# A change to a kernel

A Trainium2 kernel in raw Bass. Each change is traced through the code before it is run; then its result is given, and at the end why.

## The inputs

From the reference program:

~~~python
D_MODEL = 1024
BATCH = 1
SEQ = 256
DEPTH = 2
N_HEADS = 16
N_KV_HEADS = 4
HEAD_DIM = D_MODEL // N_HEADS
GROUP = N_HEADS // N_KV_HEADS
QKV_DIM = (N_HEADS + 2 * N_KV_HEADS) * HEAD_DIM
ROT_DIM = HEAD_DIM // 4
ROPE_THETA = 500000.0
MOBA_BLOCK = 256
MOBA_TOPK = 3
MOBA_QCHUNK = 16
SWA_WINDOW = 128
D_FF = 3584
N_EXPERTS = 8
TOP_K = 2
PLE_DIM = 256
LN_EPS = 1e-5
N_EVEN = (DEPTH + 1) // 2
N_ODD = DEPTH // 2
DN_HEADS = 4
DN_HEAD_DIM = 128
DN_WIDTH = DN_HEADS * DN_HEAD_DIM
DN_CONV = 4
DN_CHUNK = 64
SWA_HEADS = 8
SWA_HEAD_DIM = 64
SWA_WIDTH = SWA_HEADS * SWA_HEAD_DIM
DILATED_CONFIGS = ((128, 1), (512, 4), (2048, 16))
ATTN_BLOCK = 128
ROPE_DIM = SWA_HEAD_DIM // 4
D_MIX = DN_WIDTH + SWA_WIDTH
IN_SPLITS = (3 * DN_WIDTH, DN_WIDTH, DN_HEADS, DN_HEADS, SWA_WIDTH, SWA_WIDTH, SWA_WIDTH)
IN_WIDTH = sum(IN_SPLITS)
D_FF_2 = 2816
FFN_CONV = 3
NORM_EPS = 1e-6
_drawn_inputs = setup_inputs
def setup_inputs(seed=0):
    out = dict(first_inputs(seed))
    for name, value in second_inputs(seed + 1).items():
        if name != "x":
            out[name + "_2"] = value
    return out
def setup_inputs(seed=0):
    import zlib
    import numpy as np
    out = dict(_drawn_inputs(seed))
    spreads = {}
    factors = {'sinks': 5.671, 'post_ffn_norm_2': 3.32}
    for name, (base, spread) in spreads.items():
        noise = np.random.default_rng([zlib.crc32(name.encode()), seed]).standard_normal(out[name].shape)
        drawn = base * np.exp(spread * noise) if base else spread * noise
        out[name] = __import__('jax').numpy.asarray(drawn.astype(out[name].dtype))
    for name, factor in factors.items():
        out[name] = (out[name] * factor).astype(out[name].dtype)
    return out
~~~

## The kernel

This version passes the check below. Parts that the changes do not touch are left out, as marked.

~~~python
from contextlib import ExitStack
import numpy as np
import concourse.bass as bass
from concourse import mybir
F32R = mybir.dt.float32r
F32 = mybir.dt.float32
I32 = mybir.dt.int32
ALU = mybir.AluOpType
ACT = mybir.ActivationFunctionType
AXX = mybir.AxisListType.X
P = 128
S = 256
NT = S // P
DM = 1024
# ... lines 15 to 19 left out
NE = 8
# ... lines 21 to 23 left out
SPLIT = 3
# ... lines 25 to 60 left out
def constants():
    p = np.arange(P)[:, None]
    f = np.arange(P)[None, :]
    parts = {}
# ... lines 65 to 67 left out
    parts["before"] = (p < f)
    parts["fold"] = (p < 16) & (p % 8 == np.arange(8)[None, :])
    parts["iota"] = np.broadcast_to(np.arange(S)[None, :], (P, S))
# ... lines 71 to 76 stand in the diff
    ang = np.arange(S, dtype=np.float32)[:, None] * inv2[None, :]
    tab = ang.reshape(NT, P, 8).transpose(1, 0, 2).reshape(P, NT * 8).astype(np.float64)
    parts["cos2"] = np.cos(tab)
# ... lines 80 to 82 left out
    at, cols, n = {}, [], 0
    for name, a in parts.items():
        a = np.asarray(a, dtype=np.float32)
        at[name] = (n, a.shape[1])
        n += a.shape[1]
        cols.append(a)
    return np.ascontiguousarray(np.concatenate(cols, axis=1)), at
# ... lines 90 to 92 left out
class Events:
# ... lines 94 to 96 left out
    def new(self, name, step=1):
        return Event(self, name, step)
# ... lines 99 to 106 left out
        ev = self.events
        for event, n in ev.marked.items():
            ev.plan.per[event.name] = n
            event.n += (NE - 1) * n
        ev.turn = ev.marked = None
class Event:
    counts = False
    def __init__(self, events, name, step):
        self.ev, self.name, self.step, self.n = events, events.tag + name, step, 0
# ... lines 116 to 119 left out
    def mark(self, *key):
        self.n += self.step or 1
        if self.ev.marked is not None:
            self.ev.marked[self] = self.ev.marked.get(self, 0) + (self.step or 1)
            self.ev.plan.in_loop.add((self.name, key))
        self.ev.plan.value[self.name, key] = self.n
        return self.sem, self.step
    def at(self, *key):
        value = self.ev.plan.value
        v = value[self.name, key] if self.ev.plan.counted else value.get((self.name, key), 1)
        if self.counts:
            self.ev.seen = max(self.ev.seen, v + (self.ev.turn is None and (self.name, key) in self.ev.plan.in_loop)
                               * (NE - 1) * self.ev.plan.per.get(self.name, 0))
        if self.ev.turn is not None:
            return self.sem, v + self._turns()
        if (self.name, key) in self.ev.plan.in_loop:
            v += (NE - 1) * self.ev.plan.per.get(self.name, 0)
        return self.sem, v
    def last(self):
        return self.sem, self.n + self._turns()
    def first(self):
# ... lines 141 to 153 left out
    def mark(self, *key):
        use = 1
        for before, n in self.ev.plan.opens.get(self.name, ()):
            if before < self.ev.seen:
                use = max(use, n)
        self.ev.plan.value[self.name, key] = use
        if self.ev.marked is not None:
            self.ev.plan.in_loop.add((self.name, key))
        return self.sem, 1
def build_program(nc, A, plan, debug=None):
    cst_np, cst_at = constants()
    NC = cst_np.shape[1]
    with ExitStack() as ctx:
        def sb(name, shape, dt=F32):
            return ctx.enter_context(nc.sbuf_tensor(name, shape, dt))
# ... lines 169 to 172 left out
        X = sb("X", [P, NT, DM])
        R = sb("R", [P, NT, DM])
# ... lines 175 to 224 left out
        local_qT, local_kT = [arena[:, a:a + 4 * S].rearrange("p (h n) -> p h n", n=S) for a in (1536, 4096)]
        local_tmp = arena[:, 1024:1536].rearrange("p (a b c) -> p a b c", a=4, b=16)
# ... lines 227 to 235 stand in the diff
        turned_in = carve(0, [("w", (4, 4, P))])["w"]
        junk = arena[:, 7680:9728].rearrange("p (t d) -> p t d", t=NT)
        moe_junk = arena[:, 768:2816].rearrange("p (t d) -> p t d", t=NT)
        pT = arena[:, 9728:10240].rearrange("p (c n) -> p c n", c=2)
        bank = [ctx.enter_context(nc.psum_tensor(f"bank{b}", [P, 512], F32)) for b in range(8)]
        def C(name, a=0, b=None):
            at, n = cst_at[name]
            return cst[:, at + a:at + (n if b is None else b)]
        ident, ones = C("ident"), C("ones")
        used = [0]
        def sm(*shape):
            n = int(np.prod(shape))
            ap = small[:, used[0]:used[0] + n]
            used[0] += n
            if len(shape) > 1:
                letters = "abcd"[:len(shape)]
                ap = ap.rearrange("p (" + " ".join(letters) + ") -> p " + " ".join(letters),
                                  **{c: s for c, s in zip(letters[1:], shape[1:])})
            return ap
# ... lines 255 to 257 left out
        sinks = sm(NHEAD)
        nmax, rsum, rden = sm(2, 2, 2), sm(2, 2, 2), sm(2, 2, 2)
        sums, nmean, ssd, sd, rstd = sm(NT, 2), sm(NT), sm(NT), sm(NT), sm(NT)
# ... lines 261 to 268 stand in the diff
        tick = sm(9)
        spare = sm(1)
        ba, beta, sp1, sp2, gl = sm(NT, 8), sm(NT, DN_H), sm(NT, DN_H), sm(NT, DN_H), sm(NT, DN_H)
# ... lines 272 to 274 left out
        alog, dtb = sm(2, DN_H), sm(2, DN_H)
        ngc, expg, kdsc, bexp = sm(NT, DN_H), sm(NT, DN_H), sm(DN_H), sm(DN_H)
        rn8 = sm(NT, DN_H)
# ... lines 278 to 283 stand in the diff
        wba_s = sb("wba_hi_lo", [P, 2, KC, 16], F32R)
        cw = sb("cw", [P, 2, 12, 4])
        fcw = sb("fcw", [P, 44, 4])
# ... lines 287 to 293 left out
            E.groups = Groups(ev, "groups", 1)
# ... lines 295 to 302 left out
        M = events("")
        V = events("ovf_")
# ... lines 305 to 310 stand in the diff
        vecs = [ev.new(f"vec_loaded{s}", 16) for s in range(VSLOTS)]
        vec_used = ev.new("vec_used")
        mask_in = ev.new("mask_loaded", 16)
# ... lines 314 to 321 left out
        stats, rooted, prenorm, hidden = ev.new("stats"), ev.new("rooted"), ev.new("prenorm"), ev.new("hidden")
        meaned, x_half = ev.new("meaned"), ev.new("x_half_ready")
        last_half = ev.new("last_half_ready")
# ... lines 325 to 332 stand in the diff
            return (4 if stage[1] == "mix" else 0) + 2 * t + g
        def turn_before(event, *key):
            sem, v = event.at(*key)
            return sem, v - plan.per.get(event.name, 0)
# ... lines 337 to 387 left out
        after = expert_base + NE * TURN
# ... lines 389 to 402 left out
        def index(key, base=None):
            return unit_at[key] if base is None else base + order.index(key)
        order = [k for k, _, _ in EXPERT]
        def unit(E, pe, key, base=None):
# ... lines 407 to 415 left out
        def split_hi(E, ac, i):
            src = wait_loaded(E, ac, i)
            back = i - SPLIT - (1 if any(i - SPLIT <= w < i for w in whole) else 0)
# ... lines 419 to 427 left out
        def ahead(E, split, eng, key, base=None):
# ... lines 429 to 445 left out
        def _(sp):
            def overflow_loads():
# ... lines 448 to 455 stand in the diff
                        with V.ev.loop(e):
                            sp.wait_ge(V.groups.sem, e * plan.per.get("ovf_groups", 0) + 1)
                            for j, (ekey, earr, eidx) in enumerate(EXPERT):
                                if j >= RAW:
                                    sp.wait_ge(*V.lo.at("unit", j - RAW))
# ... lines 461 to 467 stand in the diff
                    sp.wait_ge(*V.lo.at("again", SPLIT - 1))
            again = [(arr, idx) for key, arr, idx in stream_order() if arr and after <= unit_at[key] < after + RAW]
            def load_first():
                for n, (i, a, b) in enumerate(PIECES):
                    cols = slice(a % 4 * 512, (b - 1) % 4 * 512 + 512)
                    sp.dma_start(Rf[:, a * S:b * S], A["xT"][:, a:b, :].rearrange("p c n -> p (c n)")).then_inc(*first_x[n].mark())
# ... lines 474 to 477 left out
                sp.dma_start(raw[:, 2, 0:half], A["wu_qkv"][0, 0][:, 0:half]).then_inc(*first_w[-1].mark())
                sp.dma_start(raw[:, 2, half:UNIT], A["wu_qkv"][0, 0][:, half:UNIT]).then_inc(*M.loaded[2].mark())
            for key, arr, idx in stream_order():
                if key == ("experts",):
                    with sp.Fori(0, NE) as e:
                        with ev.loop(e):
# ... lines 484 to 490 stand in the diff
                                    sp.wait_ge(*xg_put.at("all"))
                                    sp.wait_ge(*turn_before(M.groups, "moe", "next", "ga", 1))
                                    sp.dma_start(moe["xt"], xg_next[e, 0:P, :]).then_inc(*xt_in.mark("next"))
                                sem, v = M.lo.at("unit", expert_base + (j - RAW) % TURN)
                                sp.wait_ge(sem, v - plan.per.get("lo_ready", 0) if j < RAW else v)
                                sp.dma_start(raw[:, i % RAW, :], A[earr][e, eidx[0], eidx[1]]) \
# ... lines 497 to 507 stand in the diff
                        load_first()
                    continue
                if i >= RAW:
# ... lines 511 to 513 left out
                    sp.wait_ge(*(reader(M, old) if old in whole else M.lo.at("unit", key_of(old))))
                src = A[arr][idx] if len(idx) > 1 else A[arr][idx[0]]
                sp.dma_start(raw[:, i % RAW, :], src).then_inc(*M.loaded[i % RAW].mark())
# ... lines 517 to 523 left out
        def _(gp):
# ... lines 525 to 547 left out
            def load_layer(L):
                gp.wait_ge(*params.last())
                load((fcw[:, :, :], A["fcw"][L - 2], ("fcw", L)), (onorm[:, :], A["onorm"][L - 2], ("onorm", L)))
            gp.wait_ge(*M.loaded[1].first())
            gp.dma_start(cst[:, :], A["cst"]).then_inc(*consts.mark())
            load((pos_i[:, :], A["positions"], ("pos",)), (sinks, A["sinks"], ("sinks",)))
            load_mask(0)
            gp.wait_ge(*params.last())
            load((X[:, :, :], A["x"].rearrange("(t p) d -> p t d", p=P), ("X",)),
                 (alog, A["alog"], ("alog",)), (dtb, A["dtb"], ("dtb",)), (wr[:, :, :], A["wr"], ("wr",)))
            load_vec(0)
            load_vec(1)
            for e in range(NE + 1):
# ... lines 561 to 566 stand in the diff
                for t in range(NT):
# ... lines 568 to 597 stand in the diff
                    gp.wait_ge(*M.free[2 + t].at("qkv", L, 1, t))
                    q = att["qn"][:, t, 8 * DH:16 * DH].rearrange("p (h d) -> p h d", d=DH)
# ... lines 600 to 605 left out
                    gp.wait_ge(*pool_products.last())
                    nc.gpsimd.tensor_tensor(x1, tm[0], tm[1], ALU.subtract).then_inc(*pool_products.mark())
                    nc.gpsimd.tensor_tensor(x2, tm[2], tm[3], ALU.add).then_inc(*pool_roped.mark(L, t))
                    gp.wait_ge(*pool_roped.at(L, t))
            for L in range(2):
                rope_late(L)
                gp.wait_ge(*M.free[1].at("sc", L, 15))
# ... lines 613 to 615 left out
                gp.wait_ge(*params.last())
                load((pT, A["pT"][L], ("pT", L)))
# ... lines 618 to 624 stand in the diff
            for L in (2, 3):
                gp.wait_ge(*inverse.at(L, LEVELS - 1, "LT", 1))
                load_mask(2)
                gp.wait_ge(*M.free[1].at("sc", L, 7))
                load_vec(2 * L + 4)
                load_vec(2 * L + 5)
                if L == 2:
                    load_mask(3)
                    gp.wait_ge(*x_ready.at(2, "ffn", 1))
# ... lines 634 to 641 left out
        def _(pe):
            def open_bank(E, b):
                before, n = E.free[b].opened(E.groups)
                if before:
                    pe.wait_ge(E.free[b].sem, n)
                return bank[b]
# ... lines 648 to 674 left out
            def idle_products(b, *widths):
                pe.wait_ge(M.free[b].sem, M.free[b].n)
                for n in widths:
                    nc.tensor.matmul(bank[b][:, 0:n], ident, cst[:, 0:n], start=True, stop=True)
# ... lines 679 to 683 left out
            def part(name, L, units, n, lhs, b0, i, t, chunks=range(4)):
# ... lines 685 to 692 left out
                last = (name, L, n, t) if i else ("unit",) + key
# ... lines 694 to 697 left out
            def first_parts():
                for n, (i, a, b) in enumerate(PIECES):
# ... lines 700 to 702 left out
                    for t in range(NT):
                        o = open_bank(M, 4 + t) if n == 0 else bank[4 + t]
                        for kc in range(a, b):
                            cols = slice((kc % 4) * 512, (kc % 4 + 1) * 512)
                            mm = mm3(o[:, :], [x[:, kc, t * P:(t + 1) * P] for x in xT], [w_hi[:, i, cols], w_lo[:, i, cols]],
                                     kc == 0, kc == KC - 1)
                        last = ("qkv", 0, 2, t) if i else ("unit",) + key
# ... lines 710 to 713 left out
            def third_part(t):
# ... lines 715 to 718 left out
                for kc in range(4):
                    if kc == 2:
                        unit(M, pe, key)
                    cols = slice(kc * 512, (kc + 1) * 512)
# ... lines 723 to 934 left out
            def router():
# ... lines 936 to 940 left out
                            tile_ready((1, "mix"), t, (kc // 4,))
# ... lines 942 to 951 left out
                nc.tensor.matmul(o[:, 0:NE], C("before"), memb[:, 0, :], start=True, stop=True)
                nc.tensor.matmul(o[:, NE:2 * NE], ones, memb[:, 0, :], start=True, stop=False)
                nc.tensor.matmul(o[:, NE:2 * NE], C("before"), memb[:, 1, :], start=False, stop=True)
                nc.tensor.matmul(o[:, 2 * NE:3 * NE], ones, memb[:, 0, :], start=True, stop=False)
                nc.tensor.matmul(o[:, 2 * NE:3 * NE], ones, memb[:, 1, :], start=False, stop=True) \
                    .then_inc(*M.groups.mark("ranks"))
                idle_products(7, 512, 128)
            def gather(E, tag, which):
                pe.wait_ge(*E.dve.at(tag, which, "sel"))
                for g in range(2):
                    o = open_bank(E, 2 + g)
                    for c in range(4):
                        for t in range(NT):
                            mm = nc.tensor.matmul(o[:, c * P:(c + 1) * P], X[:, t, (4 * g + c) * P:(4 * g + c + 1) * P],
                                                  moe["sel"][:, t, :], start=(t == 0), stop=(t == NT - 1))
                    mm.then_inc(*E.groups.mark(tag, which, "ga", g))
# ... lines 968 to 973 stand in the diff
                    o = open_bank(M, 2 + g)
                    for c in range(4):
                        mm = nc.tensor.transpose(o[:, c * P:(c + 1) * P], moe["xt"][:, (4 * g + c) * P:(4 * g + c + 1) * P], ident)
                    mm.then_inc(*M.groups.mark("moe", "next", "ga", g))
# ... lines 978 to 1169 left out
            def turn_outputs(L):
                for t in range(NT):
                    pe.wait_ge(*gated.at(L, t))
                    o = open_bank(M, t)
# ... lines 1174 to 1190 stand in the diff
                def ready(t):
                    return x_ready.at(L, "ffn", t)
                def gate(nb, i, t):
# ... lines 1194 to 1206 stand in the diff
                tile_ready(stage, 0, (1,))
                gate(0, 1, 0)
# ... lines 1209 to 1218 left out
            for L in range(2):
# ... lines 1220 to 1223 left out
                turn_tile((L, "mix"), 0, lambda t: x_ready.at(L, "mix", t))
                keep_warm(WARM_LN, 6)
                turn_tile((L, "mix"), 1, lambda t: x_ready.at(L, "mix", t), half=lambda t: x_half.at(L, "mix", t))
                idle_products(3, 256)
                if L == 0:
                    dense_ffn(0)
# ... lines 1230 to 1236 stand in the diff
                    with pe.Fori(0, NE) as e:
                        overflow_skip = pe.mark_branch_hint_location()
# ... lines 1239 to 1241 left out
                    with nc.body("pe_overflow", valid_engines=[mybir.EngineType.PE]):
# ... lines 1243 to 1245 left out
                        for h in range(2):
                            pe.wait_ge(*V.free[h].at("ovf", "ye", h))
                        pe.wait_ge(*V.lo.at("again", SPLIT - 1))
                        for i in range(after, after + RAW):
# ... lines 1250 to 1255 stand in the diff
                    turn_tile((L, which), t, lambda t: prenorm.at(L, which, t), True)
                def gate_part(i, t):
# ... lines 1258 to 1276 left out
        def _(ac):
# ... lines 1278 to 1302 left out
            def exps(L, p):
# ... lines 1304 to 1308 left out
                for e in range(2):
                    for q, (a, b, at) in enumerate(TILES):
                        cols = slice(at, at + b - a + (L == 1))
# ... lines 1312 to 1397 left out
            def half_squares(L, which, t, halves):
                wait_self()
                for name, th, nb, b, key in halves:
                    if th == t:
                        ac.wait_ge(*M.groups.at(name, L, *key))
                        nc.scalar.activation(junk[:, t, nb * 512:(nb + 1) * 512], bank[b][:, :], ACT.Square,
                                             accum_out=ss[:, t, nb:nb + 1]).then_inc(*M.act.mark("sq", L, which, nb, t))
# ... lines 1405 to 1467 left out
            def experts(E, tag, base):
# ... lines 1469 to 1496 left out
                for f in range(EXP_STEPS):
# ... lines 1498 to 1502 left out
                    if E is M and f == EXP_STEPS - 1:
                        gathered(E, tag, "next")
# ... lines 1505 to 1512 stand in the diff
                    ac.wait_ge(*M.groups.at("cv", L, j))
                    for m in range(2):
                        ins = nc.scalar.activation(dn["cv"][:, 2 * j + m, :], bank[b][:, m * S:(m + 1) * S], ACT.Identity,
                                                   scale=cw[:, L - 2, 2 * j + m, 3:4])
# ... lines 1517 to 1610 left out
            for n, (i, a, b) in enumerate(PIECES[:2]):
                cols = slice(a * 512, b * 512)
                ac.dma_start(raw[:, i, cols], A["wu_qkv"][0, 4 + i][:, cols]).then_inc(*first_w[n].mark())
            for n, (i, a, b) in enumerate(PIECES):
                cols = slice(a % 4 * 512, (b - 1) % 4 * 512 + 512)
# ... lines 1616 to 1635 left out
            for L in range(2):
# ... lines 1637 to 1661 left out
                else:
# ... lines 1663 to 1665 left out
                    nc.scalar.copy(moe["lgT"][0:NE, :], bank[0][0:NE, 0:S]).then_inc(*M.free[0].mark("router"))
                    for t in range(NT):
                        ac.wait_ge(*x_ready.at(L, "mix", t))
                        ins = nc.scalar.activation(R[:, t, :], X[:, t, :], ACT.Copy, scale=ALPHA)
                    ins.then_inc(*M.act.mark("scaled"))
                    ac.wait_ge(*decided.at("m"))
                    nc.scalar.activation(w2, w2, ACT.Exp).then_inc(*M.act.mark("w2"))
# ... lines 1673 to 1678 stand in the diff
                            experts(M, "moe", expert_base)
                    ac.wait_ge(*flag_done.at())
                    r = ac.value_load(flag_i[0:1, 0:1], min_val=0, max_val=1)
                    with ac.If(r > 0):
# ... lines 1683 to 1685 left out
                        ac.wait_ge(*V.groups.at("ovf", "dn", EXP_STEPS - 1))
                        for i in range(after, after + RAW):
                            ac.wait_ge(*V.loaded[i % RAW].at("again"))
# ... lines 1689 to 1750 left out
        def _(ve):
            V_ = nc.vector
            def sync(E=M):
                ve.wait_ge(*E.dve.last())
            def step(ins, E=M, *key):
                ins.then_inc(*E.dve.mark(*key))
            def chain(ins, E=M, *key):
                step(ins, E, *key)
                sync(E)
            def walk(*key):
                ahead(M, split_lo, ve, key)
            def rest_T(stage, L, t, parts=range(2)):
                for g in parts:
# ... lines 1764 to 1766 left out
                    cols = slice(t * P, (t + 1) * P)
# ... lines 1768 to 1779 left out
            def rope(L, blocks, h0, h1, cos, sin, tiles=range(NT)):
                n_h = h1 - h0
                for t in tiles:
# ... lines 1783 to 1794 left out
                    last = V_.tensor_tensor(x2, tm[2], tm[3], ALU.add)
                    if h0 == NHEAD:
# ... lines 1797 to 1799 left out
                        last = V_.tensor_copy(att["kd"][:, t, :, 1, :], k)
# ... lines 1801 to 1818 left out
            def normalise(L, p):
# ... lines 1820 to 1822 left out
                for q, (a, c, at) in enumerate(TILES):
                    pr = att["pr"][:, i, :, at:at + c - a]
                    ins = V_.tensor_tensor(pr, pr, rden[:, i, :, q:q + 1].to_broadcast([P, 2, c - a]), ALU.mult)
# ... lines 1826 to 1880 left out
            def tile_normed(L, which, v, t, halves=False):
# ... lines 1882 to 1885 left out
                ins = V_.scalar_tensor_tensor(X[:, t, :], R[:, t, :], nmean[:, t:t + 1], g, ALU.add, ALU.mult)
# ... lines 1887 to 1896 left out
            def post_products(L, which, v, t, halves):
                w = vec_row(v)
                for name, th, nb, b, key in halves:
# ... lines 1900 to 1904 left out
                    cols = slice(nb * 512, (nb + 1) * 512)
                    step(V_.tensor_tensor(R[:, t, cols], bank[b][:, :], w[:, cols], ALU.mult))
            def post_residual(L, which, t, halves):
                ve.wait_ge(*rooted.at(L, which, t))
                chain(V_.reciprocal(rstd[:, t:t + 1], sd[:, t:t + 1]))
                if (L, which) == (3, "ffn"):
                    for nb in range(2):
                        cols = slice(nb * 512, (nb + 1) * 512)
# ... lines 1913 to 1944 left out
            def dense_dve(L):
                n = FFN_STEPS[L]
                for s in range(n):
# ... lines 1948 to 1970 left out
                    for half, buf in enumerate((ffn["cbg"], ffn["cbv"])):
# ... lines 1972 to 1983 left out
                        for m in range(2):
                            c = half * 22 + 2 * s + m
                            ins = V_.scalar_tensor_tensor(buf[:, s % 2, m, 2:S], o[:, m, 0:S - 2], fcw[:, c, 0:1],
# ... lines 1987 to 2005 left out
            ranks = bank[6][:, 0:2 * NE].rearrange("p (a b) -> p a b", b=NE)
            def route():
# ... lines 2008 to 2018 left out
                V_.tensor_scalar(memb, place8, 1.5, None, ALU.is_lt).then_inc(*member.mark())
# ... lines 2020 to 2023 left out
                V_.tensor_tensor(w2, top2[:, :, 1], top2[:, :, 0], ALU.subtract).then_inc(*decided.mark("m"))
                ve.wait_ge(*decided.at("m"))
                ve.wait_ge(*member.at())
                ve.wait_ge(*M.groups.at("ranks"))
# ... lines 2028 to 2056 stand in the diff
                    step(V_.tensor_scalar(moe["sel"][:, t, :], C("iota", tile * P, (tile + 1) * P), pcol[:, t:t + 1], None,
# ... lines 2058 to 2063 stand in the diff
                                     xe[0][:, 4 * g:4 * g + 4, :].bitcast(F32), ALU.subtract) \
                        .then_inc(*E.free[2 + g].mark(tag, which, "xe", g))
            def experts(E, tag, base, e, tile):
# ... lines 2067 to 2069 left out
                    select(E, tag, "own", e, tile)
# ... lines 2071 to 2086 left out
                def rest_h(f):
                    ve.wait_ge(*E.groups.at(tag, "tr", f))
                    ve.wait_ge(*E.act.at(tag, "hTe", f))
                    V_.tensor_tensor(hTe[1][:, f % 2, :], bank[2 + f % 2][:, :], hTe[0][:, f % 2, :].bitcast(F32), ALU.subtract) \
                        .then_inc(*E.free[2 + f % 2].mark(tag, "hTe", f))
                hidden_of(0)
# ... lines 2093 to 2098 stand in the diff
                        walk("dn", f - 1, 1)
                    if E is M and f == EXP_STEPS - 1:
# ... lines 2101 to 2103 left out
            def delta(L):
                def conv(j, b):
                    ve.wait_ge(*M.groups.at("cv", L, j))
                    ve.wait_ge(*M.act.at("tap", L, j))
                    for tap in (2, 1, 0):
                        d = 3 - tap
                        for m in range(2):
                            c = 2 * j + m
                            ins = V_.scalar_tensor_tensor(dn["cv"][:, c, d:S], bank[b][:, m * S:m * S + S - d],
# ... lines 2113 to 2155 left out
                        V_.tensor_tensor(kdsc, gr[:, :, P - 1], ngc[:, 0, :], ALU.add).then_inc(*decay.mark(L, "last"))
# ... lines 2157 to 2279 left out
                for t in range(NT):
                    for h in range(DN_H):
                        o = dn["o"][:, t * DN_H + h, :]
                        ins = V_.scalar_tensor_tensor(o, o, rn8[:, t, h:h + 1], dn["z"][:, t, h * P:(h + 1) * P], ALU.mult, ALU.mult)
# ... lines 2284 to 2287 left out
            for n, (i, a, b) in enumerate(PIECES):
                cols = slice(a % 4 * 512, (b - 1) % 4 * 512 + 512)
# ... lines 2290 to 2314 left out
            def flat(a):
# ... lines 2316 to 2327 left out
            for L in range(2):
# ... lines 2329 to 2349 left out
                norm_tile(L, "mix", 4 * L, 0, take_wo)
                norm_tile(L, "mix", 4 * L, 1, take_wo, True)
# ... lines 2352 to 2364 left out
                else:
                    split_lo(M, ve, expert_base)
                    route()
                    select(M, "moe", "first", 0, 0)
                    rows_and_gates()
# ... lines 2370 to 2376 stand in the diff
                    ve.wait_ge(*M.free[1].at("moe", "ye", 1))
                    ve.wait_ge(*flag_done.at())
                    r = ve.value_load(flag_i[0:1, 0:1], min_val=0, max_val=1)
                    with ve.If(r > 0):
                        for n, event in enumerate(V.free + [V.groups]):
                            V_.memset(tick[:, n:n + 1], 0.0).then_inc(event.sem, 1)
# ... lines 2383 to 2385 left out
                        for i in range(SPLIT):
                            u = after + i
                            ve.wait_ge(*V.hi.at("again", i))
# ... lines 2389 to 2399 stand in the diff
                    half_sums(1, 1, take_rows)
                    tile_normed(L, "ffn", 4 * L + 2, 1)
                    rest_T((L, "ffn"), L, 1)
                def gated_by(nb, t):
# ... lines 2404 to 2409 left out
                    ins = V_.tensor_tensor(x, x, att["sg"][:, 2 * nb + t, :], ALU.add)
# ... lines 2411 to 2445 left out
                post_tile(L, "mix", 4 + 2 * L, 0, wo_halves)
                walk("wo", L, 2)
                pre_scale(L, "mix", "pre", 0)
                post_tile(L, "mix", 4 + 2 * L, 1, wo_halves)
# ... lines 2450 to 2470 left out
def layout(a):
# ... lines 2472 to 2485 left out
    def rows(w):
# ... lines 2487 to 2505 left out
    for L in range(2):
        rowsv += [np32("ln_mix_g")[L], np32("ln_mix_b")[L], np32("ln_ffn_g")[L], np32("ln_ffn_b")[L]]
    for L in range(2):
# ... lines 2509 to 2519 left out
    w_in = np32("w_in_2")
# ... lines 2521 to 2553 left out
~~~

## The check

Each version is built for the chip and then run in the instruction-level simulator with its race detector on. The run must end, and the outputs must be finite and agree with the reference within bounds. A version can fail by a data race, a semaphore race, a deadlock, NaN or inf, wrong values, a read of memory that it has not written, or a refusal by the build. The simulator fills memory that was never written with NaN and refuses most reads of bytes that still belong to an earlier tile.

## Change 1, to the kernel above

~~~diff
--- before.py
+++ after.py
@@ -71,6 +71,7 @@
     other, own = np.arange(NE)[None, :], np.arange(NE)[:, None]
     parts["earlier"] = np.broadcast_to((other < own).reshape(1, NE * NE), (P, NE * NE))
     parts["base"] = np.broadcast_to(S * np.arange(NE)[None, :], (P, NE))
+    parts["which"] = np.broadcast_to(np.arange(NE)[None, :], (P, NE))
     inv = (1.0 / (np.float32(500000.0) ** (np.arange(0, 16, 2, dtype=np.float32) / np.float32(16)))).astype(np.float32)
     parts["inv"] = np.broadcast_to(inv[None, :], (P, 8))
     inv2 = (np.float32(500000.0) ** (-np.arange(0, 16, 2, dtype=np.float32) / np.float32(16))).astype(np.float32)
@@ -227,9 +228,11 @@
         ffn = carve(0, [("sg", (2, 2, S)), ("cbg", (2, 2, S)), ("cbv", (2, 2, S)), ("gg", (2, 2, S)), ("h", (2, 2, S)),
                         ("sum", (2, 2, S)), ("cor", (2, 2, S))])
         moe = carve(0, [("sel", (NT, P)), ("lgT", (S,)), ("more", (NT, NE, NE)), ("even", (NT, NE, NE)), ("sg", (2, 512)),
-                        ("h", (2, 512)), ("ye", (DM,)), ("xt", (DM,)), ("y", (2, NT, DM))])
+                        ("h", (2, 512)), ("ye", (DM,)), ("xt", (DM,)), ("last", (NT, P)), ("back", (NT, P)),
+                        ("w_slot", (2, NE))])
         xg = nc.dram_tensor("x_by_expert", [(NE + 1) * S, DM], F32, kind="Internal").ap()
         yg = nc.dram_tensor("y_by_expert", [(NE + 1) * S, DM], F32, kind="Internal").ap()
+        wg = nc.dram_tensor("weight_by_slot", [S * NE, 1], F32, kind="Internal").ap()
         def blocks_of(a, first):
             return a[first * S:(first + NE) * S, :].rearrange("(e r) d -> e r d", r=S)
         xg_next, yg_before, yg_own = blocks_of(xg, 1), blocks_of(yg, 0), blocks_of(yg, 1)
@@ -261,8 +264,9 @@
         ss = sm(NT, DN_H)
         lg, place8, slot8 = sm(NT, NE), sm(NT, NE), sm(NT, NE)
         hot, hot2 = sm(NT, 2, NE), sm(NT, 2, NE)
-        top2, row2, ends = sm(NT, 2), sm(NT, 2), sm(2, NT)
-        w1, w2, swap, wlo, whi = sm(NT), sm(NT), sm(NT), sm(NT), sm(NT)
+        top2, row2, roww, keep = sm(NT, 2), sm(NT, 2), sm(NT, 2), sm(NT, 2)
+        hotw = sm(NT, 2, NE)
+        w1, w2, w_now = sm(NT), sm(NT), sm(1)
         memb, posx = sm(NT, NE), sm(NT, NE)
         pcol = sm(NT)
         flag_f = sm(1)
@@ -278,6 +282,7 @@
         nsink = sm(NHEAD)
         x_rows = sb("x_rows", [P, 2 * NT], I32)
         y_rows = sb("y_rows", [P, 2 * NT], I32)
+        w_rows = sb("w_rows", [P, 2 * NT], I32)
         wr = sb("wr", [P, KC, NE])
         wba = sb("wba", [P, 2, KC, 8])
         wr_s = [sb(f"wr_{part}", [P, KC, NE], F32R) for part in ("hi", "lo")]
@@ -305,6 +310,7 @@
         for event in V.free + [V.groups]:
             event.n = 1
         ev = M.ev
+        results = {M: moe["ye"], V: moe["xt"]}
         x_ready = ev.new("x_ready")
         params = ev.new("params_loaded", 16)
         consts = ev.new("consts_loaded", 16)
@@ -325,8 +331,9 @@
         member, decided, flag_done = ev.new("member"), ev.new("decided"), ev.new("flag_done")
         logits, x_rows_ready, y_rows_ready = ev.new("logits"), ev.new("x_rows_ready"), ev.new("y_rows_ready")
         filled, xg_put, xt_in = ev.new("rows_filled", 16), ev.new("xg_scattered", 16), ev.new("xt_loaded", 16)
-        low_in, high_in = ev.new("low_rows_in", 16), [ev.new(f"high_rows_in{t}", 16) for t in range(NT)]
-        low_scaled, low_added = ev.new("low_scaled"), ev.new("low_added")
+        rows_in = [ev.new(f"rows_added{t}", 16) for t in range(NT)]
+        wg_put, w_in, chosen = ev.new("weights_scattered", 16), ev.new("weights_loaded", 16), ev.new("last_members")
+        zeroed = ev.new("ye_zeroed")
         angles, angles_done = ev.new("angles"), ev.new("angles_done")
         squares, decay, inverse, gated = ev.new("squares"), ev.new("decay"), ev.new("inverse"), ev.new("gated")
         def turn_bank(stage, t, g):
@@ -448,8 +455,8 @@
                 sp.wait_ge(*flag_done.at())
                 r = sp.value_load(flag_i[0:1, 0:1], min_val=0, max_val=1)
                 with sp.If(r > 0):
-                    sp.wait_ge(*M.put.at("last"))
-                    sp.dma_start(yg_own[0, P:S, :], moe["ye"]).then_inc(*V.put.mark("first"))
+                    sp.wait_ge(*M.groups.at("moe", "next", "ga", 1))
+                    sp.dma_start(yg_own[0, P:S, :], moe["xt"]).then_inc(*V.put.mark("first"))
                     for i in range(after, after + RAW):
                         wait_loaded(M, sp, i)
                     with sp.Fori(0, NE) as e:
@@ -461,7 +468,7 @@
                                 sp.dma_start(raw[:, j % RAW, :], A[earr][e, eidx[0], eidx[1]]) \
                                     .then_inc(*V.loaded[j % RAW].mark())
                             sp.wait_ge(*V.free[1].at("ovf", "ye", 1))
-                            sp.dma_start(yg_own[e, P:S, :], moe["ye"]).then_inc(*V.put.mark("own"))
+                            sp.dma_start(yg_own[e, P:S, :], moe["xt"]).then_inc(*V.put.mark("own"))
                     for i, (arr, idx) in zip(range(after, after + RAW), again):
                         sp.dma_start(raw[:, i % RAW, :], A[arr][idx] if len(idx) > 1 else A[arr][idx[0]]) \
                             .then_inc(*V.loaded[i % RAW].mark("again"))
@@ -484,7 +491,7 @@
                             for j, (ekey, earr, eidx) in enumerate(EXPERT):
                                 i = expert_base + j
                                 if j == PUT_AT:
-                                    sp.wait_ge(*M.dve.at("moe", "zeroed"))
+                                    sp.wait_ge(*zeroed.at())
                                     sp.wait_ge(*turn_before(M.free[1], "moe", "ye", 1))
                                     sp.dma_start(yg_before[e, 0:P, :], moe["ye"]).then_inc(*M.put.mark("before"))
                                 if j == GET_AT:
@@ -497,11 +504,7 @@
                                     .then_inc(*M.loaded[i % RAW].mark())
                     continue
                 if unit_at[key] == after + RAW:
-                    sp.wait_ge(*M.free[1].at("moe", "ye", 1))
-                    sp.dma_start(yg[NE * S:NE * S + P, :], moe["ye"]).then_inc(*M.put.mark("last"))
                     overflow_loads()
-                    for t in range(NT):
-                        sp.wait_ge(*high_in[t].at(t))
                 i = unit_at[key]
                 if i < 3:
                     if i == 0:
@@ -561,6 +564,7 @@
                 gp.dma_start(xg[e * S:e * S + P, :], A["x"][0:P, :]).then_inc(*filled.mark())
                 gp.dma_start(yg[e * S + P:(e + 1) * S, :], A["x"][P:S, :]).then_inc(*filled.mark())
             gp.dma_start(yg[NE * S:NE * S + P, :], A["x"][0:P, :]).then_inc(*filled.mark())
+            gp.dma_start(wg, A["x"][0:S * NE // DM, :].rearrange("a (b o) -> (a b) o", o=1)).then_inc(*filled.mark())
             def dispatch():
                 gp.wait_ge(*filled.last())
                 gp.wait_ge(*x_rows_ready.at())
@@ -568,30 +572,28 @@
                     for k in range(2):
                         gp.indirect_dma_start(xg, bass.IndirectOffsetOnAxis(ap=x_rows[:, 2 * t + k:2 * t + k + 1], axis=0),
                                               X[:, t, :], None).then_inc(*xg_put.mark("all"))
-            def fetch(which, t, event):
-                col = NT * which + t
-                gp.indirect_dma_start(moe["y"][:, which, t, :], None, yg if which else yg[0:NE * S, :],
-                                      bass.IndirectOffsetOnAxis(ap=y_rows[:, col:col + 1], axis=0)).then_inc(*event.mark(t))
+            def weights():
+                gp.wait_ge(*y_rows_ready.at())
+                for k, w in enumerate((w1, w2)):
+                    for t in range(NT):
+                        gp.indirect_dma_start(wg, bass.IndirectOffsetOnAxis(ap=w_rows[:, 2 * t + k:2 * t + k + 1], axis=0),
+                                              w[:, t:t + 1], None).then_inc(*wg_put.mark("all"))
+                gp.wait_ge(*wg_put.at("all"))
+                gp.dma_start(moe["w_slot"], wg.rearrange("(h r e) o -> r h (e o)", r=P, e=NE)).then_inc(*w_in.mark())
             def collect():
-                gp.wait_ge(*y_rows_ready.at())
                 gp.wait_ge(*M.put.at("before"))
                 gp.wait_ge(*flag_done.at())
                 r = gp.value_load(flag_i[0:1, 0:1], min_val=0, max_val=1)
                 with gp.If(r > 0):
                     gp.wait_ge(*V.put.at("own"))
-                for t in range(NT):
-                    fetch(0, t, low_in)
-                gp.wait_ge(*low_in.last())
                 gp.wait_ge(*M.act.at("scaled"))
-                for t in range(NT):
-                    y = moe["y"][:, 0, t, :]
-                    nc.gpsimd.tensor_scalar(y, y, wlo[:, t:t + 1], None, ALU.mult).then_inc(*low_scaled.mark(t))
-                for t in range(NT):
-                    gp.wait_ge(*low_scaled.at(t))
-                    nc.gpsimd.tensor_tensor(R[:, t, :], R[:, t, :], moe["y"][:, 0, t, :], ALU.add).then_inc(*low_added.mark(t))
-                gp.wait_ge(*M.put.at("last"))
-                for t in range(NT):
-                    fetch(1, t, high_in[t])
+                for k in range(2):
+                    for t in range(NT):
+                        if k:
+                            gp.wait_ge(*rows_in[t].at(0))
+                        gp.indirect_dma_start(R[:, t, :], None, yg,
+                                              bass.IndirectOffsetOnAxis(ap=y_rows[:, 2 * t + k:2 * t + k + 1], axis=0),
+                                              compute_op=ALU.add).then_inc(*rows_in[t].mark(k))
             def rope_late(L):
                 gp.wait_ge(*angles_done.at("cos"))
                 for t in range(NT):
@@ -618,7 +620,10 @@
                 if L == 0:
                     load_vec(4)
                     load_vec(5)
+            gp.wait_ge(*x_ready.at(1, "mix", 1))
+            nc.gpsimd.memset(moe["ye"], 0.0).then_inc(*zeroed.mark())
             dispatch()
+            weights()
             load_both()
             load_layer(2)
             collect()
@@ -968,6 +973,20 @@
             def gathered(E, tag, which):
                 for g in range(2):
                     pe.wait_ge(*E.free[2 + g].at(tag, which, "xe", g))
+            def last_members():
+                pe.wait_ge(*chosen.at())
+                o = open_bank(M, 1)
+                for t in range(NT):
+                    mm = nc.tensor.transpose(o[:, t * P:(t + 1) * P], moe["last"][:, t, :], ident)
+                mm.then_inc(*M.groups.mark("last", "members"))
+            def last_rows():
+                pe.wait_ge(*M.free[1].at("last", "members"))
+                for t in range(NT):
+                    for nb in range(2):
+                        pe.wait_ge(*M.free[nb].at("moe", "ye", nb))
+                        o = open_bank(M, 2 * t + nb)
+                        nc.tensor.matmul(o[:, :], moe["back"][:, t, :], moe["ye"][:, nb * 512:(nb + 1) * 512], start=True, stop=True) \
+                            .then_inc(*M.groups.mark("last", "rows", t, nb))
             def turn_tokens():
                 pe.wait_ge(*xt_in.at("next"))
                 for g in range(2):
@@ -1174,17 +1193,17 @@
                     for h in range(DN_H):
                         mm = nc.tensor.transpose(o[:, h * P:(h + 1) * P], dn["o"][:, t * DN_H + h, :], ident)
                     mm.then_inc(*M.groups.mark("oT", L, t))
-            def embeddings(L, nb):
+            def embeddings(L, nb, tiles=range(NT)):
                 u = wait_loaded(M, pe, unit_at["pp", L])
                 pe.wait_ge(*params.at("pT", L))
-                for t in range(NT):
+                for t in tiles:
                     o = open_bank(M, 4 + 2 * nb + t)
                     for kc in range(2):
                         mm = nc.tensor.matmul(o[:, :], pT[:, kc, t * P:(t + 1) * P],
                                               u[:, kc * DM + nb * 512:kc * DM + (nb + 1) * 512],
                                               start=(kc == 0), stop=(kc == 1))
                     mm.then_inc(*M.groups.mark("pp", L, nb, t))
-                if nb:
+                if nb and NT - 1 in tiles:
                     released(M, unit_at["pp", L], "pp", L, 1, 1)
             def embedding_gate(L):
                 stage = (L, "ffn")
@@ -1194,13 +1213,10 @@
                     part("pg", L, "pg", nb, xT, 2 * nb, i, t)
                 embeddings(L, 0)
                 if L:
-                    embeddings(L, 1)
-                    idle_products(3, 512, 512)
+                    embeddings(L, 1, (0,))
+                    idle_products(0, 512, 512)
                 turn_tile(stage, 0, ready, half=(lambda t: x_half.at(L, "ffn", t)) if L else None)
-                if L == 0:
-                    embeddings(L, 1)
-                else:
-                    idle_products(3, 256, 256)
+                embeddings(L, 1, (1,) if L else range(NT))
                 tile_ready(stage, 0, (0,))
                 gate(0, 0, 0)
                 turn_tile(stage, 1, ready)
@@ -1230,7 +1246,9 @@
                 else:
                     router()
                     gather(M, "moe", "first")
-                    idle_products(7, 512, 512)
+                    idle_products(7, 512)
+                    last_members()
+                    idle_products(7, 512)
                     pe.wait_ge(*flag_done.at())
                     r = pe.value_load(flag_i[0:1, 0:1], min_val=0, max_val=1)
                     gathered(M, "moe", "first")
@@ -1250,6 +1268,7 @@
                             pe.wait_ge(*V.loaded[i % RAW].at("again"))
                         pe.br("pe_past_overflow")
                     nc.switch_bb("pe_past_overflow")
+                    last_rows()
                 embedding_gate(L)
             for L in range(2, 4):
                 def enter(which, t):
@@ -1505,8 +1524,10 @@
                 walk("dn", EXP_STEPS - 1, 0)
                 ac.wait_ge(*E.groups.at(tag, "dn", EXP_STEPS - 1))
                 ac.wait_ge(*(M.put.at("before") if E is M else turn_before(V.put, "own")))
+                ac.wait_ge(*E.dve.at(tag, "weight"))
                 for h in range(2):
-                    nc.scalar.copy(moe["ye"][:, h * 512:(h + 1) * 512], bank[h][:, :]).then_inc(*E.free[h].mark(tag, "ye", h))
+                    nc.scalar.activation(results[E][:, h * 512:(h + 1) * 512], bank[h][:, :], ACT.Identity, scale=w_now[:, 0:1]) \
+                        .then_inc(*E.free[h].mark(tag, "ye", h))
                 walk("dn", EXP_STEPS - 1, 1)
             def delta(L):
                 def tap(j, b):
@@ -1673,6 +1694,9 @@
                     for i in range(2, SPLIT):
                         split_hi(M, ac, expert_base + i)
                     gathered(M, "moe", "first")
+                    ac.wait_ge(*M.groups.at("last", "members"))
+                    nc.scalar.copy(moe["back"].rearrange("p t n -> p (t n)"), bank[1][:, 0:NT * P]) \
+                        .then_inc(*M.free[1].mark("last", "members"))
                     nc.scalar.preload_act_table(ACT.Silu)
                     with ac.Fori(0, NE) as e:
                         with ev.loop(e):
@@ -2028,29 +2052,34 @@
                 chain(V_.scalar_tensor_tensor(posx, ranks, 1.0, memb, ALU.add, ALU.mult))
                 chain(V_.tensor_scalar(posx, posx, -1.0, None, ALU.add))
             def rows_and_gates():
-                chain(V_.tensor_tensor(slot8, ranks, C("base").unsqueeze(1).to_broadcast([P, NT, NE]), ALU.add))
+                flat = [a.rearrange("p a b -> p (a b)") for a in (row2, roww)]
+                past = float((NE - 1) * S)
+                step(V_.tensor_tensor(slot8, ranks, C("base").unsqueeze(1).to_broadcast([P, NT, NE]), ALU.add))
+                step(V_.scalar_tensor_tensor(place8, ranks, float(NE), C("which").unsqueeze(1).to_broadcast([P, NT, NE]),
+                                             ALU.mult, ALU.add))
                 V_.tensor_reduce(flag_f, bank[6][:, 2 * NE:3 * NE], AXX, ALU.max).then_inc(*M.free[6].mark("ranks"))
+                sync()
+                step(V_.tensor_tensor(hot2, hot, slot8.unsqueeze(2).to_broadcast([P, NT, 2, NE]), ALU.mult))
                 ve.wait_ge(*M.free[6].at("ranks"))
                 chain(V_.tensor_scalar(flag_f, flag_f, float(P) + 0.5, None, ALU.is_gt))
                 V_.tensor_copy(flag_i[:, :], flag_f).then_inc(*flag_done.mark())
-                chain(V_.tensor_tensor(hot2, hot, slot8.unsqueeze(2).to_broadcast([P, NT, 2, NE]), ALU.mult))
                 chain(V_.tensor_reduce(row2, hot2, AXX, ALU.add))
-                V_.tensor_copy(x_rows[:, :], row2.rearrange("p a b -> p (a b)")).then_inc(*x_rows_ready.mark())
-                step(V_.tensor_reduce(ends[:, 0, :], row2, AXX, ALU.min))
-                chain(V_.tensor_reduce(ends[:, 1, :], row2, AXX, ALU.max))
-                chain(V_.tensor_scalar(ends, ends, float(S), None, ALU.add))
-                chain(V_.tensor_copy(y_rows[:, :], ends.rearrange("p a b -> p (a b)")))
+                V_.tensor_copy(x_rows[:, :], flat[0]).then_inc(*x_rows_ready.mark())
+                step(V_.tensor_tensor(hotw, hot, place8.unsqueeze(2).to_broadcast([P, NT, 2, NE]), ALU.mult))
+                step(V_.tensor_scalar(keep, row2, past + P - 0.5, None, ALU.is_gt))
                 ve.wait_ge(*M.act.at("w2"))
                 chain(V_.tensor_scalar(w1, w2, 1.0, None, ALU.add))
+                step(V_.tensor_reduce(roww, hotw, AXX, ALU.add))
+                step(V_.scalar_tensor_tensor(keep, row2, past - 0.5, keep, ALU.is_lt, ALU.add))
                 chain(V_.reciprocal(w1, w1))
+                step(V_.tensor_copy(w_rows[:, :], flat[1]))
+                step(V_.scalar_tensor_tensor(row2, row2, float(S), keep, ALU.add, ALU.mult))
                 chain(V_.tensor_tensor(w2, w2, w1, ALU.mult))
-                step(V_.tensor_tensor(swap, row2[:, :, 0], row2[:, :, 1], ALU.is_gt))
-                chain(V_.tensor_tensor(wlo, w2, w1, ALU.subtract))
-                chain(V_.tensor_tensor(swap, swap, wlo, ALU.mult))
-                step(V_.tensor_tensor(wlo, w1, swap, ALU.add))
-                V_.tensor_tensor(whi, w2, swap, ALU.subtract).then_inc(*y_rows_ready.mark())
-                sync()
-                ve.wait_ge(*y_rows_ready.at())
+                V_.tensor_copy(y_rows[:, :], flat[0]).then_inc(*y_rows_ready.mark())
+            def select_last():
+                for t in range(NT):
+                    ins = V_.tensor_scalar(moe["last"][:, t, :], C("iota", 0, P), posx[:, t, NE - 1:NE], None, ALU.is_equal)
+                ins.then_inc(*chosen.mark())
             def select(E, tag, which, e, tile):
                 chain(V_.tensor_copy(pcol, posx[:, :, e]), E)
                 for t in range(NT):
@@ -2058,6 +2087,8 @@
                                           ALU.is_equal), E, tag, which, "sel")
             def rest_x(E, tag, which):
                 for g in range(2):
+                    if g and which == "first":
+                        select_last()
                     ve.wait_ge(*E.groups.at(tag, which, "ga", g))
                     ve.wait_ge(*E.act.at(tag, which, "xe", g))
                     V_.tensor_tensor(xe[1][:, 4 * g:4 * g + 4, :], bank[2 + g][:, :].rearrange("p (c n) -> p c n", n=P),
@@ -2093,6 +2124,10 @@
                 for f in range(EXP_STEPS):
                     if f + 1 < EXP_STEPS:
                         hidden_of(f + 1)
+                    if f == 1:
+                        ve.wait_ge(*w_in.at())
+                        ve.wait_ge(*turn_before(E.free[1], tag, "ye", 1))
+                        step(V_.tensor_copy(w_now, moe["w_slot"][:, tile:tile + 1, e]), E, tag, "weight")
                     rest_h(f)
                     if f:
                         walk("dn", f - 1, 0)
@@ -2370,7 +2405,6 @@
                     rest_x(M, "moe", "first")
                     for i in range(1, SPLIT):
                         split_lo(M, ve, expert_base + i)
-                    step(V_.memset(moe["ye"], 0.0), M, "moe", "zeroed")
                     with ve.Fori(0, NE) as e:
                         with ev.loop(e):
                             experts(M, "moe", expert_base, e, 0)
@@ -2389,11 +2423,12 @@
                             V_.tensor_tensor(w_lo[:, place(u), :], raw[:, u % RAW, :], w_hi[:, place(u), :].bitcast(F32), ALU.subtract) \
                                 .then_inc(*V.lo.mark("again", i))
                     def take_rows(t, nb, total):
-                        ve.wait_ge(*high_in[t].at(t))
-                        ve.wait_ge(*low_added.at(t))
+                        ve.wait_ge(*rows_in[t].at(1))
+                        ve.wait_ge(*M.groups.at("last", "rows", t, nb))
                         cols = slice(nb * 512, (nb + 1) * 512)
-                        chain(V_.scalar_tensor_tensor(R[:, t, cols], moe["y"][:, 1, t, cols], whi[:, t:t + 1], R[:, t, cols],
-                                                      ALU.mult, ALU.add, accum_out=total))
+                        V_.scalar_tensor_tensor(R[:, t, cols], bank[2 * t + nb][:, :], 1.0, R[:, t, cols],
+                                                ALU.mult, ALU.add, accum_out=total).then_inc(*M.free[2 * t + nb].mark("last", "rows", t, nb))
+                        ve.wait_ge(*M.free[2 * t + nb].at("last", "rows", t, nb))
                     norm_tile(L, "ffn", 4 * L + 2, 0, take_rows, True)
                     half_sums(1, 0, take_rows)
                     rest_T((L, "ffn"), L, 0)
~~~

### Trace

1. Hunks in order.
- Constant `which` (8 columns).
- `moe` loses `y`, gains `last`, `back`, `w_slot`; DRAM `wg` [2048,1].
- Small tiles `roww`, `keep`, `hotw`, `w_now`; `w_rows`.
- `results` sends M to `ye`, V to `xt`; new events.
- SP: the overflow uses `xt`; the "last" put and the `high_in` waits go.
- Pool: fills `wg`, zeroes `ye`, scatters and reloads weights, accumulates into `R`.
- PE: `last_members` (bank 1), `last_rows` (banks 0-3), embeddings split by tile, idle products moved to bank 0.
- ACT: scales by `w_now`, copies `back`.
- DVE: new index arithmetic, `select_last`, weight copy, `take_rows` from PSUM.

2. Arena. In `moe`: `sel` 0-256, `lgT` to 512, `more` 640, `even` 768, `sg` 1792, `h` 2816, `ye` 3840, `xt` 4864, `last` 5120, `back` 5376, `w_slot` 5392. The old `y` ran to 8960, so the area shrinks. `moe_junk` is 768:2816 and `junk` starts at 7680; neither meets the new names. Pool's early memset of `ye` follows `x_ready.at(1, "mix", 1)`, the second normalised tile, which needs the finished attention output. The full `att` layout is left out.

3. Index arithmetic on DVE. Is any operand read before it is written?
- `slot8` and `place8` are followed by `sync()`, then `hot2` reads `slot8`.
- The `chain` on `flag_f` waits for the last DVE count, covering `hot2`, before the reduction to `row2`.
- `hotw` and the first `keep` are covered by the `w1` chain before `roww` and the second `keep`.
- The reciprocal chain covers those before `w_rows` and the in-place `row2`; the `w2` chain covers these before `y_rows`.
- `x_rows` read `row2` several waited instructions before its rewrite; the Trainium skill calls the VectorE queue strict FIFO.
Each reader has a wait. `place8` and `slot8` each take one PSUM input (`ranks`) and one from SBUF, which is legal.

4. Values. `past` = 7*256 = 1792. For expert 3, rank 5: row 773, `keep` = 0+1, y row 1029, which is block 4 row 5, where `yg_before[4]` puts expert 3's result. For expert 7, rank 5: row 1797, `keep` = 0, y row 0. At rank 130: row 1922 > 1919.5, `keep` = 1, row 2178, inside 2304 and in `yg_own[7, P:S]`. Row 0 is written by the put at e = 0 from `ye`, then zero. So the last expert's first tile adds nothing here and must come from `last_rows`.

5. Zeroing. The e = 0 put waits on `zeroed.at()` and `turn_before(M.free[1], ...)`, now the use opened by `last_members`. ACT frees that before its Fori. Can that close a cycle? PE gathers both groups, then waits for `chosen`; DVE reaches `select_last` at g = 1, before waiting for `ga` 1, and needs only `ga` 0 and ACT's `xe` 0. ACT runs `gathered` before its wait for `members`. No cycle.

6. Weights. `w_rows` = rank*8 + expert, at most 255*8+7 = 2047, and unique for each (rank, expert), so no scatter collision. Who initialises unused slots? `gp.dma_start(wg, A["x"][0:2,:]...)`, 2048 elements, waited for by `filled.last()` in `dispatch`. `y_rows_ready` comes after the synced `w_rows`, `w1` and `w2`. `wg_put.at("all")` waits for all four scatters before `w_slot` loads. The view `(h r e) o -> r h (e o)` puts rank h*128+r at `[r, h, e]`, which matches `w_slot[:, tile:tile+1, e]`. Column k = 0 pairs with `w1` = 1/(1+exp(diff)), the top choice, and k = 1 with `w2`.

7. `w_now` across turns. At f = 1 DVE waits for `w_in` and for ACT's previous `ye` at h = 1, then copies; ACT waits for `E.dve.at(tag, "weight")` and reads both halves. In turn 3 the copy follows turn 2's second read. Before the overflow, DVE waits for `M.free[1].at("moe", "ye", 1)`, so V's first copy cannot overtake M's last read. Could the wait deadlock? ACT's `ye` of turn e-1 needs the put of turn e-1 and earlier `rest_h` work only, and Pool's weight path needs nothing from the loop. No.

8. Overflow. `xt` is reused: SP's "first" put waits for `M.groups.at("moe", "next", "ga", 1)`, the last transpose of `xt`, so its last load has landed and been read. ACT waits for `turn_before(V.put, "own")` before writing `xt`, so "first" has finished, and e = 0's own put overwrites those rows later. `ye` keeps expert 7's first tile throughout.

9. `last_rows`. `last[token, slot]` compares `iota` 0..127 with `posx[:, t, 7]`; nonmembers hold -1. Its transpose `back[slot, token]` as lhsT with `ye[slot, d]` yields [token, d]. Spare slots are finite, scaled by finite `wg` fill, and multiplied by 0. PE waits for `back` through `free[1]` and for `ye` through `free[0]` and `free[1]` "moe ye". Banks 0-3 are opened with the usual wait; each output is 512 fp32, one bank.

10. Accumulating DMA. Pool issues it, and the Trainium skill ties accumulate to SWDGE. It also warns that two accumulates on the same bytes lose data: for each t, k = 1 waits for `rows_in[t].at(0)` = 16, the full increment, and DVE waits for 32. `R` is final after `M.act.at("scaled")`. `yg` is settled after the last "before" put, and after V's "own" on overflow. The dropped "last" put leaves block 8's first rows at their fill, never selected because `keep` is 0 there. Repeated source row 0 is harmless: a source may repeat.

11. Bank order after the loop. `idle_products(0, 512, 512)` waits on bank 0's count; does it trample `last_rows`? The body of `opened` is left out, but the same routine served bank 3. DVE's `take_rows(0, 0)` needs only Pool and the already issued `last_rows`, so the release comes. `turn_tile` 0 uses banks 0 and 1, tile 1 uses 2 and 3, each after `take_rows` marks them. Embeddings use 4, 5, 6, then 7 later. DVE does tile 0, then `half_sums(1, 0)`, then `rest_T`; PE turns tile 0 once its norm is ready. `released` still happens once, at t = 1. No cycle.

12. `take_rows` replaced `chain` by an increment of `M.free[2 * t + nb]` and a wait on it, so `R` and `total` are complete before later DVE reads. The operands are one PSUM tensor, one SBUF tensor and an immediate, as the engine allows.

13. SP dropped its `high_in` waits; the loads after them write only `raw`, guarded by their own reader waits, while Pool now writes `R`. No protection of `raw` left with them.

14. Weighing: no fault was found. The riskiest new access is the double accumulate into `R`, closed by `gp.wait_ge(*rows_in[t].at(0))` and DVE's wait for `rows_in[t].at(1)`. The residual doubt is the bookkeeping of bank uses in omitted lines. The forecast is that the version passes.

Verdict before the run: it passes the check (chance of passing: 77 in 100).

### Result

The version passed the check. It also gave the right result on a Trainium2 chip.

## Why change 1 passed

A near version deadlocked:

~~~text
DeadlockException: Deadlock detected!
simulate(): machine quiescent with 22 timeline(s) still parked — deadlock:
  core 0 I-1088: parked on SemWait { wait: SyncWait { sync_type: semaphore, id: 197, ant_name: Some("inverse"), wait_mode: sem_ge_imm, wait_value: Some(14), wait_reg: None }, receive_overhead_ns: 8 }
  core 0 I-11660: parked on SemWait { wait: SyncWait { sync_type: semaphore, id: 100, ant_name: Some("groups"), wait_mode: sem_ge_imm, wait_value: Some(630), wait_reg: None }, receive_overhead_ns: 8 }
[cut]
~~~

From that version to this one:

~~~diff
--- before.py
+++ after.py
@@ -564,4 +564,5 @@
                 gp.dma_start(xg[e * S:e * S + P, :], A["x"][0:P, :]).then_inc(*filled.mark())
                 gp.dma_start(yg[e * S + P:(e + 1) * S, :], A["x"][P:S, :]).then_inc(*filled.mark())
+            gp.dma_start(yg[NE * S:NE * S + P, :], A["x"][0:P, :]).then_inc(*filled.mark())
             gp.dma_start(wg, A["x"][0:S * NE // DM, :].rearrange("a (b o) -> (a b) o", o=1)).then_inc(*filled.mark())
             def dispatch():
@@ -1193,8 +1194,8 @@
                         mm = nc.tensor.transpose(o[:, h * P:(h + 1) * P], dn["o"][:, t * DN_H + h, :], ident)
                     mm.then_inc(*M.groups.mark("oT", L, t))
-            def embeddings(L, nb):
+            def embeddings(L, nb, tiles=range(NT)):
                 u = wait_loaded(M, pe, unit_at["pp", L])
                 pe.wait_ge(*params.at("pT", L))
-                for t in range(NT):
+                for t in tiles:
                     o = open_bank(M, 4 + 2 * nb + t)
                     for kc in range(2):
@@ -1203,5 +1204,5 @@
                                               start=(kc == 0), stop=(kc == 1))
                     mm.then_inc(*M.groups.mark("pp", L, nb, t))
-                if nb:
+                if nb and NT - 1 in tiles:
                     released(M, unit_at["pp", L], "pp", L, 1, 1)
             def embedding_gate(L):
@@ -1213,11 +1214,8 @@
                 embeddings(L, 0)
                 if L:
-                    embeddings(L, 1)
-                    idle_products(3, 512, 512)
+                    embeddings(L, 1, (0,))
+                    idle_products(0, 512, 512)
                 turn_tile(stage, 0, ready, half=(lambda t: x_half.at(L, "ffn", t)) if L else None)
-                if L == 0:
-                    embeddings(L, 1)
-                else:
-                    idle_products(3, 256, 256)
+                embeddings(L, 1, (1,) if L else range(NT))
                 tile_ready(stage, 0, (0,))
                 gate(0, 0, 0)
~~~

The easiest place to break was the PE filler after `last_rows`. `o = open_bank(M, 2 * t + nb)` now gives banks 0 to 3 a further use, freed by DVE in `take_rows`. DVE runs `half_sums(1, 0, take_rows)`, then `rest_T((L, "ffn"), L, 0)`, and only then `half_sums(1, 1, take_rows)`, which frees bank 3. `rest_T` needs the transposes PE issues in `turn_tile(stage, 0, ...)`.

The near version put `idle_products(3, 512, 512)` before that `turn_tile`. Its `pe.wait_ge(M.free[b].sem, M.free[b].n)` waits for bank 3: PE waits for DVE, and DVE waits for PE. `idle_products(0, 512, 512)` waits for `take_rows(0, 0)`, which DVE does before `rest_T`. This cycle follows from the code.

The message does not name the pair. The park on `groups` at 630 is likely a reader of a PE group that PE never reaches, and the park on `inverse` a layer-2 wait starved behind it.

Before change 1 the same `idle_products(3, ...)` lines were safe because no `last_rows` use kept bank 3 open for the norm. Putting tile 1 of the second embedding half after `turn_tile` supplies PE work in place of the second bank-3 filler. Restoring only the bank number was not run.

The trace in hindsight. The forecast was right. Step 11 decided it: bank 0's release needs only Pool and the already issued `last_rows`, and the result confirms that no cycle closes there. It did not note why bank 3 would fail, and step 14 named the double accumulate as the riskiest access instead. Step 7 is false in "needs the put of turn e-1 and earlier `rest_h` work only": ACT's `ye` also waits for `E.groups.at(tag, "dn", EXP_STEPS - 1)` and `E.dve.at(tag, "weight")`. The conclusion there stands. The left-out body of `opened` in step 11 and the `att` layout in step 2 were rested on; the pass settles both for this run.

To carry over. When a change gives a PSUM bank a new late reader, check every existing wait on that bank's release: the engine that frees it must not first need work queued behind that wait, as DVE's bank-3 release needed `turn_tile` here.
